# A change to a kernel

A Trainium2 kernel in Tile for eight cores. Each change is traced through the code before it is run; then its result is given, and at the end why.

## The inputs

From the reference program:

~~~python
D_MODEL = 1024
BATCH = 1
SEQ = 1024
DEPTH = 1
ATT_HEADS = 8
ATT_HEAD_DIM = 64
ATT_WIDTH = ATT_HEADS * ATT_HEAD_DIM
Q_BLOCK = 128
FORGET_BIAS_CENTER = 2.0
GM_GROUPS = 4
GM_GROUP_DIM = 128
GM_WIDTH = GM_GROUPS * GM_GROUP_DIM
GM_CHUNK = 128
PEER_HEADS = 8
PEER_KEY_DIM = 256
PEER_HALF = PEER_KEY_DIM // 2
N_KEYS = 128
N_EXPERTS = N_KEYS * N_KEYS
PEER_TOPK = 16
PEER_TOK_BLOCK = 128
IN_COLS = 3 * ATT_WIDTH + ATT_HEADS + 2 * GM_WIDTH + 2 * D_MODEL
SPLIT_POINTS = (ATT_WIDTH, 2 * ATT_WIDTH, 3 * ATT_WIDTH, 3 * ATT_WIDTH + ATT_HEADS,
                3 * ATT_WIDTH + ATT_HEADS + 2 * GM_WIDTH,
                3 * ATT_WIDTH + ATT_HEADS + 2 * GM_WIDTH + D_MODEL)
EPS = 1e-6
kernel_name = "fox_gmlp_peer_adaln_hybrid"
_drawn_inputs = setup_float32
def setup_float32(seed: int = 0) -> dict:
    key = jax.random.key(0)
    ks = jax.random.split(key, 20)
    nrm = jax.random.normal
    L, D = DEPTH, D_MODEL
    return {
        "x": nrm(ks[0], (BATCH, SEQ, D), jnp.float32),
        "c": nrm(ks[1], (BATCH, D), jnp.float32),
        "w_mod": nrm(ks[2], (L, D, 6 * D), jnp.float32) * (0.5 * D ** -0.5),
        "b_mod": nrm(ks[3], (L, 6 * D), jnp.float32) * 0.02,
        "norm1_g": 1.0 + 0.05 * nrm(ks[4], (L, D), jnp.float32),
        "w_in": nrm(ks[5], (L, D, IN_COLS), jnp.float32) * D ** -0.5,
        "b_forget": FORGET_BIAS_CENTER + 0.5 * nrm(ks[6], (L, ATT_HEADS), jnp.float32),
        "ln_v_g": 1.0 + 0.05 * nrm(ks[7], (L, GM_WIDTH), jnp.float32),
        "w_spatial": nrm(ks[8], (L, GM_GROUPS, GM_CHUNK, GM_CHUNK), jnp.float32) * GM_CHUNK ** -0.5,
        "b_spatial": 1.0 + 0.1 * nrm(ks[9], (L, GM_GROUPS, GM_CHUNK), jnp.float32),
        "w_branch_a": nrm(ks[10], (L, ATT_WIDTH, D), jnp.float32) * ATT_WIDTH ** -0.5,
        "w_branch_b": nrm(ks[11], (L, GM_WIDTH, D), jnp.float32) * GM_WIDTH ** -0.5,
        "w_out": nrm(ks[12], (L, D, D), jnp.float32) * D ** -0.5,
        "norm2_g": 1.0 + 0.05 * nrm(ks[13], (L, D), jnp.float32),
        "w_query": nrm(ks[14], (L, D, PEER_HEADS * PEER_KEY_DIM), jnp.float32) * D ** -0.5,
        "sub_keys": nrm(ks[15], (L, PEER_HEADS, 2, N_KEYS, PEER_HALF), jnp.float32) * PEER_HALF ** -0.5,
        "expert_u": nrm(ks[16], (L, N_EXPERTS, D), jnp.float32) * D ** -0.5,
        "expert_v": nrm(ks[17], (L, N_EXPERTS, D), jnp.float32) * PEER_HEADS ** -0.5,
        "final_g": 1.0 + 0.05 * nrm(ks[18], (D,), jnp.float32),
    }
def setup_float32(seed=0):
    import zlib
    import numpy as np
    out = dict(_drawn_inputs(seed))
    spreads = {}
    factors = {'b_mod': 3.358,
     'norm1_g': 4.522,
     'b_forget': 2.716,
     'ln_v_g': 8.0,
     'b_spatial': 4.318,
     'norm2_g': 14.066}
    for name, (base, spread) in spreads.items():
        noise = np.random.default_rng([zlib.crc32(name.encode()), seed]).standard_normal(out[name].shape)
        drawn = base * np.exp(spread * noise) if base else spread * noise
        out[name] = __import__('jax').numpy.asarray(drawn.astype(out[name].dtype))
    for name, factor in factors.items():
        out[name] = (out[name] * factor).astype(out[name].dtype)
    return out
def setup_inputs():
    return {k: jnp.asarray(v).astype(jnp.bfloat16) for k, v in setup_float32(0).items()}
~~~

## The kernel

This version passes the check below.

~~~python
from contextlib import ExitStack
import numpy as np
import ml_dtypes
import concourse.bass as bass
from concourse import mybir
AF = mybir.ActivationFunctionType
OP = mybir.AluOpType
AX = mybir.AxisListType
F32 = mybir.dt.float32
BF16 = mybir.dt.bfloat16
I32 = mybir.dt.int32
U16 = mybir.dt.uint16
PS = bass.MemoryType.PSUM
GROUPS = [list(range(8))]
EPS = 1e-6
CORES = ("core_a", "core_b", "hbm")
TC = 16
def input_shard_spec():
    return {
        "b_forget": (None, CORES),
        "expert_u": (None, CORES, None),
        "expert_v": (None, CORES, None),
    }
def _consts():
    bf = ml_dtypes.bfloat16
    ident = np.eye(128, dtype=np.float32)
    tri = np.triu(np.ones((128, 128), np.float32))
    neg = np.where(np.arange(128)[None, :] > np.arange(128)[:, None], -1e30, 0.0).astype(np.float32)
    mask = np.zeros((112, 8), np.float32)
    for r in range(24):
        mask[64 + r, r % 8] = 1.0
    for r in range(16):
        mask[96 + r, r % 8] = 1.0
    iota = np.tile(np.arange(128, dtype=np.int32), (128, 1))
    iob = np.repeat(np.arange(128, dtype=np.float32), TC)[None, :]
    return dict(
        identb=ident.astype(bf), identf=ident, tri=tri, neg=neg.astype(bf), negt=neg.T.astype(bf),
        mask=mask, iota=iota, iob=iob.astype(bf),
    )
def kernel(tc, ins, outs):
    nc = tc.nc
    out = outs[0]
    V, A, T, G, S = nc.vector, nc.scalar, nc.tensor, nc.gpsimd, nc.sync
    KB = 1024
    pid = nc.sync.partition_id()
    cd = {k: nc.inline_tensor(np.ascontiguousarray(v), name="k_" + k) for k, v in _consts().items()}
    with (
        tc.tile_pool(name="m", bufs=1) as m,
        tc.tile_pool(name="sm", bufs=1) as sm,
        tc.tile_pool(name="psum", bufs=1, space=PS) as psum,
    ):
        def at(kb, shape, dt, name, bufs=1):
            return m.tile(shape, dt, name=name, tag=name, offset=int(kb * KB), bufs=bufs)
        def ps1(shape, dt=F32, name="ps1"):
            return psum.tile(shape, dt, name=name, tag="b1", bufs=4)
        def ps2(shape, dt=F32, name="ps2"):
            return psum.tile(shape, dt, name=name, tag="b2", bufs=2)
        identb = sm.tile([128, 128], BF16, name="identb")
        identf = sm.tile([128, 128], F32, name="identf")
        iota = sm.tile([128, 128], I32, name="iota")
        mod_cols = sm.tile([128, 16], F32, name="mod_cols")
        ng = sm.tile([128, 72], BF16, name="ng")
        mhalf = sm.tile([128, 1], F32, name="mhalf")
        epst = sm.tile([128, 1], F32, name="epst")
        c_sb = sm.tile([128, 8], BF16, name="c_sb")
        bfor = sm.tile([128, 1], BF16, name="bfor")
        mask8 = sm.tile([112, 8], F32, name="mask8")
        tiles = (tc, ins, out, nc, pid, cd, at, ps1, ps2, m, sm)
        with tc.manual_schedule():
            _body(*tiles, identb, identf, iota, mod_cols, ng, mhalf, epst, c_sb, bfor, mask8)
def _body(tc, ins, out, nc, pid, cd, at, ps1, ps2, m, sm, identb, identf, iota, mod_cols, ng, mhalf, epst, c_sb, bfor,
          mask8):
    V, A, T, G, S = nc.vector, nc.scalar, nc.tensor, nc.gpsimd, nc.sync
    KB = 1024
    A.preload_act_table_set("natural_log_exp_and_others")
    S.dma_start(out=c_sb[:], in_=ins["c"][0, :].rearrange("(p k) -> p k", p=128))
    wmd = ins["w_mod"][0].rearrange("(p k) m -> p k m", p=128)
    w_mod1 = at(90, [128, 8, 256], BF16, "w_mod1")
    for k in range(0, 8, 4):
        S.dma_start(out=w_mod1[:, k:k + 4], in_=wmd[:, k:k + 4, bass.ds(pid * 256, 256)])
    S.dma_start(out=identb[:], in_=cd["identb"][:, :])
    ngr = at(59.5, [72, 128], BF16, "ngr")
    for w, g in enumerate((ins["norm1_g"][0, :], ins["norm2_g"][0, :], ins["final_g"][:])):
        S.dma_start(out=ngr[w * 8:w * 8 + 8, :], in_=g.rearrange("(k p) -> k p", p=128))
    S.dma_start(out=ngr[24:72, :], in_=ins["b_mod"][0, :].rearrange("(k p) -> k p", p=128))
    def ring(name):
        return m.tile([128, 1024], BF16, name=name, tag="ring", offset=122 * KB, bufs=8)
    xs = []
    wall = at(146, [128, 8, 577], BF16, "wall")
    w_in = ins["w_in"][0].rearrange("(k p) c -> p k c", p=128)
    def xload(b):
        xt = ring("xt")
        S.dma_start(out=xt[:], in_=ins["x"][0, b * 128:(b + 1) * 128, :])
        xs.append(xt)
    def wload(c0, c1, src):
        S.dma_start(out=wall[:, :, c0:c1], in_=w_in[:, :, bass.ds(src, c1 - c0)])
    for b in range(4):
        xload(b)
    wload(128, 192, pid * 64 + 1024)
    wload(192, 193, pid + 1536)
    wload(0, 64, pid * 64)
    wload(64, 128, pid * 64 + 512)
    for b in range(4, 8):
        xload(b)
    wload(193, 321, pid * 128 + 1544)
    A.dma_start(out=bfor[:], in_=ins["b_forget"][0:1, 0:1].broadcast_to([128, 1]))
    A.dma_start(out=identf[:], in_=cd["identf"][:, :])
    tri = at(6, [128, 128], F32, "tri")
    neg = at(4, [128, 128], BF16, "neg")
    negt = at(4.25, [128, 128], BF16, "negt")
    lng = at(6.5, [128, 512], BF16, "lng")
    wsp = at(7.5, [128, 4, 128], BF16, "wsp")
    bsp = at(8.5, [128, 4, 128], BF16, "bsp")
    S.dma_start(out=mask8[:], in_=cd["mask"][:, :])
    S.dma_start(out=tri[:], in_=cd["tri"][:, :])
    S.dma_start(out=neg[:], in_=cd["neg"][:, :])
    S.dma_start(out=negt[:], in_=cd["negt"][:, :])
    wload(321, 449, pid * 128 + 2568)
    wload(449, 577, pid * 128 + 3592)
    w_mod2 = at(106, [128, 8, 512], BF16, "w_mod2")
    S.dma_start(out=w_mod2[:], in_=wmd[:, :, bass.ds(pid * 512 + 2048, 512)])
    S.dma_start(out=wsp[:], in_=ins["w_spatial"][0].rearrange("g t s -> t g s"))
    S.dma_start(out=lng[:], in_=ins["ln_v_g"][0:1, :].broadcast_to([128, 512]))
    S.dma_start(out=bsp[:], in_=ins["b_spatial"][0:1].broadcast_to([128, 4, 128]))
    V.memset(mhalf[:], -0.5)
    V.memset(epst[:], EPS)
    qT = at(186.5, [112, 1024], BF16, "qT")
    kT = at(188.5, [112, 1024], BF16, "kT")
    vb = at(199.75, [128, 8, 65], BF16, "vb")
    one = sm.tile([128, 128], F32, name="one")
    lf = sm.tile([128, 9], F32, name="lf")
    cp = sm.tile([128, 88], BF16, name="cp")
    mp = sm.tile([128, 112], BF16, name="mp")
    G.memset(qT[64:96, :], -1.0)
    G.memset(kT[64:96, :], 0.0)
    G.memset(kT[96:112, :], 1.0)
    G.memset(vb[:, :, 64:65], 1.0)
    V.memset(one[:], 1.0)
    V.memset(lf[:, 0:1], 0.0)
    V.memset(cp[:], 0.0)
    V.memset(mp[:], 0.0)
    sc = sm.tile([128, 8], F32, name="sc")
    sil = sm.tile([128, 8], BF16, name="sil")
    A.activation(sc[:], c_sb[:], AF.Exp, scale=-1.0)
    V.tensor_scalar(sc[:], sc[:], 1.0, None, OP.add)
    V.reciprocal(sc[:], sc[:])
    V.tensor_tensor(sil[:], sc[:], c_sb[:], OP.mult)
    def modmm(n, w, cc, raw, sem):
        pm = ps1([128, n], name="pm")
        for j in range(n):
            for k in range(8):
                T.matmul(pm[:, j:j + 1], w[:, k, j * 128:(j + 1) * 128], sil[:, k:k + 1], start=k == 0, stop=k == 7)
        mine = sm.tile([128, n], F32, name="mine%d" % n)
        V.tensor_copy(mine[:], pm[:])
        inc = cc.remote_dma_broadcast_einops(raw[:], mine[:], remote_sem=sem, repeat="R p f -> S p R f")
        cc.wait_inc(sem, inc, acquire=[raw[:]])
    raw1, raw2 = [sm.tile([128, 8, n], F32, name="raw%d" % n) for n in (2, 4)]
    with tc.collective(replica_groups=GROUPS, shared_outs=[raw1[:]], sems=1) as cc:
        modmm(2, w_mod1, cc, raw1, cc.sems[0])
    mod2 = sm.tile([128, 32], F32, name="mod2")
    xT = at(74, [128, 8, 1024], BF16, "xT")
    ssq = sm.tile([128, 8], F32, name="ssq")
    rst = sm.tile([128, 8], F32, name="rst")
    a1 = sm.tile([128, 8], F32, name="a1")
    a2 = sm.tile([128, 8], F32, name="a2")
    shb = sm.tile([128, 8, 2], BF16, name="shb")
    wm = at(155.25, [128, 8, 577], BF16, "wm")
    def xtr(b):
        junk = at(190.5, [128, 1024], BF16, "junk")
        A.activation(junk[:], xs[b][:], AF.Square, accum_out=ssq[:, b:b + 1])
        pt = ps1([128, 8, 128], BF16, name="pt")
        for k in range(8):
            T.transpose(pt[:, k, :], xs[b][:, k * 128:(k + 1) * 128], identb[:])
        return pt
    def xev(b, pt):
        V.tensor_copy(xT[:, :, b * 128:(b + 1) * 128], pt[:])
    for b in range(4):
        xev(b, xtr(b))
    png = ps1([128, 72], BF16, name="png")
    T.transpose(png[:], ngr[:], identb[0:72, 0:72])
    V.tensor_copy(ng[:], png[:])
    V.tensor_tensor(mod_cols[:], raw1[:].rearrange("p r j -> p (r j)"), ng[:, 24:40], OP.add)
    V.scalar_tensor_tensor(a1[:], mod_cols[:, 8:16], 1.0, ng[:, 0:8], OP.add, OP.mult)
    V.tensor_copy(shb[:, :, 0], mod_cols[:, 0:8])
    V.tensor_tensor(shb[:, :, 1], mod_cols[:, 0:8], shb[:, :, 0], OP.subtract)
    for k in range(8):
        V.tensor_scalar(wm[:, k, 0:193], wall[:, k, 0:193], a1[:, k:k + 1], None, OP.mult)
    pwarm = ps1([128, 128], name="pwarm")
    for _ in range(16):
        T.matmul(pwarm[:], identb[:], identb[:], start=True, stop=True)
    pbv = ps1([128, 65], name="pbv")
    for k in range(8):
        for w in range(2):
            T.matmul(pbv[:], shb[:, k, w:w + 1].broadcast_to([128, 128]), wall[:, k, 128:193],
                     start=k + w == 0, stop=k + w == 8)
    pbq = ps1([128, 2], name="pbq")
    for k in range(8):
        T.matmul(pbq[:], wall[:, k, 0:128], shb[:, k, :], start=k == 0, stop=k == 7)
    vbias = sm.tile([128, 65], F32, name="vbias")
    biasq = sm.tile([128, 1], F32, name="biasq")
    bias3 = sm.tile([128, 3], F32, name="bias3")
    bq8 = sm.tile([128, 1], F32, name="bq8")
    fbias = sm.tile([128, 1], F32, name="fbias")
    pv = ps2([128, 8, 128], name="pv")
    def vmm_(b):
        for k in range(8):
            T.matmul(pv[:, b, 0:65], xT[:, k, b * 128:(b + 1) * 128], wm[:, k, 128:193], start=k == 0, stop=k == 7)
    pqs = []
    def qkmm(h, k0=0, k1=8):
        if k0 == 0:
            pqs.append(ps1([128, 512], name="pq"))
        for k in range(k0, k1):
            T.matmul(pqs[h][:], wm[:, k, 0:128], xT[:, k, h * 512:(h + 1) * 512], start=k == 0, stop=k == 7)
    pt = xtr(4)
    V.tensor_copy(vbias[:], pbv[:])
    V.tensor_reduce(biasq[:], pbq[:], AX.X, OP.add)
    xev(4, pt)
    V.tensor_tensor(fbias[:], vbias[:, 64:65], bfor[:], OP.add)
    V.tensor_scalar(bq8[:], biasq[:], 0.125, None, OP.mult)
    for b in range(2):
        vmm_(b)
    xev(5, xtr(5))
    for b in range(2, 4):
        vmm_(b)
    xev(6, xtr(6))
    vmm_(4)
    vmm_(5)
    xev(7, xtr(7))
    A.activation(rst[:], ssq[:], AF.Ln, scale=1.0 / 1024, bias=epst[:])
    A.activation(rst[:], rst[:], AF.Exp, scale=-0.5)
    vmm_(6)
    vmm_(7)
    rhl = sm.tile([128, 8, 2], BF16, name="rhl")
    V.tensor_copy(rhl[:, :, 0], rst[:])
    V.tensor_tensor(rhl[:, :, 1], rst[:], rhl[:, :, 0], OP.subtract)
    for k in range(3):
        A.activation(wm[:, k, 193:321], wall[:, k, 193:321], AF.Copy, scale=a1[:, k:k + 1])
    for k in range(8):
        G.tensor_scalar(wm[:, k, 321:577], wall[:, k, 321:577], a1[:, k:k + 1], None, OP.mult)
    keysT = at(0, [128, 16, 128], BF16, "keysT")
    def keys_tr(l8):
        pk = ps2([128, 8, 128], BF16, name="pk")
        for n in range(8):
            T.transpose(pk[:, n, :], kn[:, l8 * 8 + n, :], identb[:])
        A.copy(keysT[:].rearrange("d l (a j) -> d j l a", j=16)[:, l8 * 8:l8 * 8 + 8],
               pk[:].rearrange("d j (l a) -> d j l a", a=8))
    uT = at(10, [128, 8, 2048], BF16, "uT")
    uns = {}
    def uload(e):
        uns[e] = ring("un")
        return S.dma_start(out=uns[e][:], in_=ins["expert_u"][0, e * 128:(e + 1) * 128, :])
    def after(late, early):
        tc.add_manual_dep(late.ins, early.ins.name, mybir.DependencyInfo(
            mybir.DependencyClass.Sync, mybir.DependencyReason.DATA), reason="issue order of loads and exchanges")
    def utr(e, eng, big=False):
        pu = (ps2 if big else ps1)([128, 8, 128], BF16, name="pu")
        for k in range(8):
            T.transpose(pu[:, k, :], uns[e][:, k * 128:(k + 1) * 128], identb[:])
        if eng is A:
            A.copy(uT[:, :, e * 128:(e + 1) * 128], pu[:])
        elif eng is V:
            V.tensor_copy(uT[:, :, e * 128:(e + 1) * 128], pu[:])
        else:
            return pu
    kn = at(98, [128, 16, 128], BF16, "kn")
    S.dma_start(out=kn[:], in_=ins["sub_keys"][0].rearrange("h p (a j) d -> (h p a) j d", j=16))
    for e in range(8):
        uload(e)
    wb = at(138, [128, 4, 1024], BF16, "wb")
    S.dma_start(out=wb[:], in_=ins["w_branch_b"][0].rearrange("(k p) m -> p k m", p=128))
    wa = at(90, [128, 4, 1024], BF16, "wa")
    S.dma_start(out=wa[:], in_=ins["w_branch_a"][0].rearrange("(k p) m -> p k m", p=128))
    x_own = at(180.5, [128, 1024], BF16, "x_own")
    S.dma_start(out=x_own[:], in_=ins["x"][0, bass.ds(pid * 128, 128), :])
    wo = at(106, [128, 8, 1024], BF16, "wo")
    wod = ins["w_out"][0].rearrange("(k p) m -> p k m", p=128)
    S.dma_start(out=wo[:, 0:4], in_=wod[:, 0:4])
    S.dma_start(out=wo[:, 4:8], in_=wod[:, 4:8])
    prb = ps2([128, 8, 128], name="prb")
    for b in range(8):
        for w in range(2):
            T.matmul(prb[:, b, :], rhl[:, b, w:w + 1].broadcast_to([128, 128]), identb[:], start=w == 0, stop=w == 1)
    rb = at(182.5, [128, 1024], F32, "rb")
    qkmm(0, 0, 4)
    vt = at(195, [128, 8, 65], F32, "vt")
    fl = sm.tile([128, 8], F32, name="fl")
    nab = sm.tile([128, 8], F32, name="nab")
    lex = sm.tile([128, 8], F32, name="lex")
    V.tensor_tensor(fl[:], pv[:, :, 64], rst[:], OP.mult)
    V.tensor_scalar(fl[:], fl[:], fbias[:], None, OP.add)
    V.scalar_tensor_tensor(nab[:], fl[:], -1.0, fl[:], OP.mult, OP.min)
    A.activation(nab[:], nab[:], AF.Exp)
    A.activation(nab[:], nab[:], AF.Ln, bias=1.0)
    A.copy(rb[:].rearrange("p (b t) -> p b t", b=8), prb[:])
    for k in range(3, 8):
        A.activation(wm[:, k, 193:321], wall[:, k, 193:321], AF.Copy, scale=a1[:, k:k + 1])
    V.tensor_tensor(vt[:], pv[:, :, 0:65], rst[:].unsqueeze(2).broadcast_to([128, 8, 65]), OP.mult)
    V.scalar_tensor_tensor(lf[:, 1:9], fl[:], 0.0, nab[:], OP.min, OP.subtract)
    V.tensor_tensor_scan(lex[:], one[:, 0:8], lf[:, 0:8], 0.0, OP.mult, OP.add)
    V.tensor_tensor(vb[:, :, 0:64], vt[:, :, 0:64], vbias[:, 0:64].unsqueeze(1).broadcast_to([128, 8, 64]), OP.add)
    pc = ps1([128, 8], name="pc")
    T.matmul(pc[:], tri[:], lf[:, 1:9], start=True, stop=False)
    T.matmul(pc[:], one[:], lex[:], start=False, stop=True)
    qkmm(0, 4)
    qkmm(1, 0, 3)
    def qk_evac(h):
        hs = slice(h * 512, (h + 1) * 512)
        qk = at(170.5, [128, 512], F32, "qk", bufs=2)
        V.tensor_tensor(qk[:], pqs[h][:], rb[:, hs], OP.mult)
        A.activation(qT[0:64, hs], qk[0:64, :], AF.Identity, scale=0.125, bias=bq8[0:64, :])
        A.activation(kT[0:64, hs], qk[64:128, :], AF.Identity, bias=biasq[64:128, :])
    zs = at(164.5, [128, 8, 128], BF16, "zs")
    zgs = [at(166.5 + 2 * n, [128, 8, 128], BF16, "zg%d" % n) for n in range(2)]
    def zmm(n, h, pz=None):
        ks = range(8) if pz is None else range(4, 8)
        if pz == "first":
            ks = range(4)
        if pz in (None, "first"):
            pz = ps1([128, 512], name="pz")
        for k in ks:
            T.matmul(pz[:], wm[:, k, 193 + n * 128:321 + n * 128], xT[:, k, h * 512:(h + 1) * 512],
                     start=k == 0, stop=k == 7)
        return pz
    zts = {}
    def zcopy(h, pz):
        zts[h] = at(66 + 2 * h, [128, 512], F32, "zt0%d" % h)
        A.copy(zts[h][:], pz[:])
    def zevac(n, h, pz):
        zt = at(70, [128, 512], F32, "zt", bufs=2)
        V.tensor_tensor(zt[:], pz[:], rb[:, h * 512:(h + 1) * 512], OP.mult)
        return A.activation(zgs[n - 1][:, h * 4:(h + 1) * 4, :], zt[:].rearrange("p (b t) -> p b t", b=4), AF.Identity,
                     bias=bias3[:, n:n + 1])
    r1 = sm.tile([128, 8], F32, name="r1")
    r2 = sm.tile([128, 8], F32, name="r2")
    V.tensor_copy(cp[:, 64:72], pc[:])
    V.tensor_tensor(r1[:], pc[:], cp[:, 64:72], OP.subtract)
    V.tensor_copy(cp[:, 72:80], r1[:])
    V.tensor_tensor(r2[:], r1[:], cp[:, 72:80], OP.subtract)
    V.tensor_copy(cp[:, 80:88], r2[:])
    qk_evac(0)
    pct = ps1([88, 128], BF16, name="pct")
    T.transpose(pct[:], cp[:], identb[:])
    qkmm(1, 3)
    def cumrows(hf):
        ms = slice(4 * hf, 4 * hf + 4)
        V.tensor_tensor(kT[64:88, hf * 512:(hf + 1) * 512].rearrange("p (b k) -> p b k", b=4),
                        pct[64:88, :].unsqueeze(1).broadcast_to([24, 4, 128]),
                        mask8[64:88, ms].unsqueeze(2).broadcast_to([24, 4, 128]), OP.mult)
    cumrows(0)
    qk_evac(1)
    cumrows(1)
    mxs = sm.tile([128, 8], F32, name="mxs")
    mres = sm.tile([128, 8], F32, name="mres")
    pT = at(190.5, [128, 36, 128], BF16, "pT")
    off = {}
    o = 0
    for hf in range(2):
        for j in range(4 * hf + 4):
            off[hf, j] = o
            o += hf * 4 + 4 - max(j, hf * 4)
    def smm(i):
        n = (i + 1) * 128
        sp = ps2([128, 1024], name="sp")
        for c0 in range(0, n, 512):
            c1 = min(n, c0 + 512)
            last = c1 == n
            T.matmul(sp[:, c0:c1], qT[0:88, i * 128:n], kT[0:88, c0:c1], start=True, stop=not last)
            if last:
                T.matmul(sp[:, i * 128:n], identb[:], neg[:], start=False, stop=True)
        return sp
    def smx(i, sp):
        V.tensor_reduce(mxs[:, i:i + 1], sp[:, 0:(i + 1) * 128], AX.X, OP.max, negate=True)
    def mparts(hf):
        ms = slice(4 * hf, 4 * hf + 4)
        V.tensor_copy(mp[:, 96 + 4 * hf:100 + 4 * hf], mxs[:, ms])
        V.tensor_tensor(mres[:, ms], mxs[:, ms], mp[:, 96 + 4 * hf:100 + 4 * hf], OP.subtract)
        V.tensor_copy(mp[:, 104 + 4 * hf:108 + 4 * hf], mres[:, ms])
        pmt = ps1([112, 128], BF16, name="pmt")
        T.transpose(pmt[:], mp[:], identb[:])
        return pmt
    def mrows(hf, pmt):
        V.tensor_tensor(qT[96:112, hf * 512:hf * 512 + 512].rearrange("p (b k) -> p b k", b=4),
                        pmt[96:112, :].unsqueeze(1).broadcast_to([16, 4, 128]),
                        mask8[96:112, 4 * hf:4 * hf + 4].unsqueeze(2).broadcast_to([16, 4, 128]), OP.mult)
    def pexp(hf, j):
        q0 = max(j * 128, hf * 512)
        n = hf * 512 + 512 - q0
        st_ = ps1([128, 512], name="st_")
        diag = j >= 4 * hf
        T.matmul(st_[:, 0:n], kT[:, j * 128:(j + 1) * 128], qT[:, q0:q0 + n], start=True, stop=not diag)
        if diag:
            T.matmul(st_[:, 0:128], identb[:], negt[:], start=False, stop=True)
        o = off[hf, j]
        A.activation(pT[:, o:o + n // 128, :], st_[:, 0:n].rearrange("p (b q) -> p b q", q=128), AF.Exp)
    yT = at(151, [128, 1024], BF16, "yT")
    def pvy(hf):
        py = ps1([128, 4, 128], name="py")
        for i in range(4 * hf, 4 * hf + 4):
            for j in range(i + 1):
                T.matmul(py[:, i % 4, 0:65], pT[:, off[hf, j] + i - max(j, 4 * hf), :], vb[:, j, :],
                         start=j == 0, stop=j == i)
        return py
    def yout(hf, py):
        rs = sm.tile([128, 4], F32, name="rs", tag="rs", bufs=2)
        ysc = at(153, [128, 4, 2, 64], BF16, "ysc", bufs=2)
        V.reciprocal(rs[:], py[:, :, 64])
        V.tensor_tensor(ysc[:], py[:, :, 0:64].unsqueeze(2).broadcast_to([128, 4, 2, 64]),
                        rs[:].unsqueeze(2).unsqueeze(3).broadcast_to([128, 4, 2, 64]), OP.mult)
        pyt = ps1([128, 4, 128], BF16, name="pyt")
        for i in range(4):
            T.transpose(pyt[:, i, :], ysc[:, i].rearrange("t w d -> t (w d)"), identb[:])
        return V.tensor_copy(yT[:, hf * 512:(hf + 1) * 512].rearrange("p (b q) -> p b q", b=4), pyt[:])
    zr = at(170.5, [128, 8, 128], BF16, "zr")
    zgr = [at(172.5 + 2 * n, [128, 8, 128], BF16, "zgr%d" % n) for n in range(2)]
    ya = at(102, [128, 8, 128], BF16, "ya")
    yp = at(104, [128, 4, 128], BF16, "yp")
    A.preload_act_table_set("exp_and_others")
    exchanges = ExitStack()
    cc = exchanges.enter_context(tc.collective(
        replica_groups=GROUPS, shared_outs=[t[:] for t in (zr, ya, zgr[0], zgr[1], raw2)], sems=5))
    sps = [smm(0), smm(1)]
    pbc = ps1([128, 3, 2], name="pbc")
    for n, c0 in enumerate((193, 321, 449)):
        for k in range(8):
            T.matmul(pbc[:, n, :], wall[:, k, c0:c0 + 128], shb[:, k, :], start=k == 0, stop=k == 7)
    smx(0, sps[0])
    sp2 = smm(2)
    smx(1, sps[1])
    sp3 = smm(3)
    smx(2, sp2)
    sp4 = smm(4)
    smx(3, sp3)
    sp5 = smm(5)
    pmt = mparts(0)
    pz00 = zmm(0, 0, "first")
    smx(4, sp4)
    mrows(0, pmt)
    smx(5, sp5)
    smx(6, smm(6))
    for j in range(4):
        pexp(0, j)
    smx(7, smm(7))
    zcopy(0, zmm(0, 0, pz00))
    pyA = pvy(0)
    pmt = mparts(1)
    mrows(1, pmt)
    modmm(4, w_mod2, cc, raw2, cc.sems[4])
    for j in range(6):
        pexp(1, j)
    pz01 = zmm(0, 1, "first")
    for j in range(6, 8):
        pexp(1, j)
    yout(0, pyA)
    pyB = pvy(1)
    pus = [utr(0, None, True)]
    zcopy(1, zmm(0, 1, pz01))
    y_done = yout(1, pyB)
    pus.append(utr(1, None, True))
    for h in range(2):
        V.tensor_tensor(zts[h][:], zts[h][:], rb[:, h * 512:(h + 1) * 512], OP.mult)
    V.tensor_reduce(bias3[:], pbc[:], AX.X, OP.add)
    for h in range(2):
        A.activation(zs[:, h * 4:(h + 1) * 4, :], zts[h][:].rearrange("p (b t) -> p b t", b=4), AF.Gelu_apprx_tanh,
                     bias=bias3[:, 0:1])
    g1row = at(176.5, [128, 1024], F32, "g1row")
    for e in range(8, 10):
        d = uload(e)
        if e == 8:
            after(d, y_done)
    wqs = []
    wqd = ins["w_query"][0].rearrange("(k p) m -> p k m", p=128)
    def wqload(n):
        w = at(42 + 8 * n, [128, 8, 512], BF16, "wq%d" % n)
        wqs.append(w)
        return [S.dma_start(out=w[:, k:k + 4], in_=wqd[:, k:k + 4, n * 512:(n + 1) * 512]) for k in (0, 4)]
    rv = sm.tile([128, 1], F32, name="rv")
    st = sm.tile([128, 6], F32, name="st")
    mv = sm.tile([128, 2], F32, name="mv")
    vl = at(146, [128, 512], F32, "vl")
    vl2 = at(148, [128, 512], BF16, "vl2")
    wsT = at(105, [128, 4, 128], BF16, "wsT")
    a2a = "R p (S f) -> S p R f"
    inc1 = cc.remote_dma_broadcast_einops(ya[:], yT[:], remote_sem=cc.sems[1], rearrange=a2a)
    inc0 = cc.remote_dma_broadcast_einops(
        zr[:], zs[:].rearrange("p r t -> p (r t)"), remote_sem=cc.sems[0], rearrange=a2a)
    cc.wait_inc(cc.sems[0], inc0, acquire=[zr[:]])
    g0_done = zevac(1, 0, zmm(1, 0))
    after(wqload(0)[0], g0_done)
    for e in range(2):
        V.tensor_copy(uT[:, :, e * 128:(e + 1) * 128], pus[e][:])
    pw = ps1([128, 4, 128], BF16, name="pw")
    for g in range(4):
        T.transpose(pw[:, g, :], wsp[:, g, :], identb[:])
    V.tensor_tensor(wsT[:], pw[:], tri[:].unsqueeze(1).broadcast_to([128, 4, 128]), OP.mult)
    zevac(1, 1, zmm(1, 1))
    inc2 = cc.remote_dma_broadcast_einops(
        zgr[0][:], zgs[0][:].rearrange("p r t -> p (r t)"), remote_sem=cc.sems[2], rearrange=a2a)
    V.tensor_tensor(mod2[:], raw2[:].rearrange("p r j -> p (r j)"), ng[:, 40:72], OP.add)
    V.scalar_tensor_tensor(a2[:], mod2[:, 16:24], 1.0, ng[:, 8:16], OP.add, OP.mult)
    pz20 = zmm(2, 0)
    mdram = nc.dram_tensor("mod_scratch", [8, 128], F32)
    grow = at(50, [8, 128], F32, "grow")
    pg = ps1([8, 128], name="pg")
    T.transpose(pg[:], mod2[:, 0:8], identf[:])
    A.activation(grow[:], pg[:], AF.Copy, scale=0.5)
    S.dma_start(out=mdram[:, :], in_=grow[:])
    S.dma_start(out=g1row[:], in_=mdram[:, :].rearrange("r f -> (r f)").unsqueeze(0).broadcast_to([128, 1024]))
    pvv = ps1([128, 4, 128], BF16, name="pvv")
    for g in range(4):
        T.transpose(pvv[:, g, :], zr[:, 4 + g, :], identb[:])
    V.bn_stats(st[:], pvv[:].rearrange("p g t -> p (g t)"))
    V.bn_aggr(mv[:], st[:])
    V.tensor_scalar(rv[:], mv[:, 1:2], EPS, None, OP.add)
    G.tensor_tensor(rv[:], rv[:], mhalf[:], OP.pow)
    cc.wait_inc(cc.sems[1], inc1, acquire=[ya[:]])
    for w in range(2):
        V.tensor_copy(yp[64 * w:64 * w + 64], ya[64 * w:64 * w + 64].rearrange("p (n w) t -> p n w t", w=2)[:, :, w, :])
    zevac(2, 0, pz20)
    V.tensor_scalar(vl[:], pvv[:].rearrange("p g t -> p (g t)"), mv[:, 0:1], rv[:], OP.subtract, OP.mult)
    V.tensor_tensor(vl2[:], vl[:], lng[:], OP.mult)
    g_done = zevac(2, 1, zmm(2, 1))
    inc3 = cc.remote_dma_broadcast_einops(
        zgr[1][:], zgs[1][:].rearrange("p r t -> p (r t)"), remote_sem=cc.sems[3], rearrange=a2a)
    cc.wait_inc(cc.sems[2], inc2, acquire=[zgr[0][:]])
    cc.wait_inc(cc.sems[3], inc3, acquire=[zgr[1][:]])
    exchanges.close()
    after(wqload(1)[1], g_done)
    wqload(2)
    wqload(3)
    gts = [at(160.5 + 4 * n, [128, 8, 128], F32, "gt%d" % n) for n in range(2)]
    for n in range(2):
        A.activation(gts[n][:], zgr[n][:], AF.Tanh, scale=0.5)
    pmx = ps1([128, 4, 128], name="pmx")
    for g in range(4):
        T.matmul(pmx[:, g, :], vl2[:, g * 128:(g + 1) * 128], wsT[:, g, :], start=True, stop=True)
    ybf = at(158.5, [128, 4, 128], F32, "ybf")
    ybT = at(149, [128, 4, 128], BF16, "ybT")
    V.tensor_tensor(ybf[:], pmx[:], bsp[:], OP.add)
    V.tensor_tensor(ybT[:], ybf[:], zr[:, 0:4, :], OP.mult)
    ma = at(186.5, [128, 8, 128], F32, "ma")
    mb = at(182.5, [128, 8, 128], F32, "mb")
    mgT = at(190.5, [128, 8, 128], BF16, "mgT")
    pa = ps2([128, 8, 128], name="pa")
    for n in range(8):
        for k in range(4):
            T.matmul(pa[:, n, :], wa[:, k, n * 128:(n + 1) * 128], yp[:, k, :], start=k == 0, stop=k == 3)
    pbs = [ps1([128, 4, 128], name="pb") for _ in range(2)]
    for n in range(8):
        for k in range(4):
            T.matmul(pbs[n // 4][:, n % 4, :], wb[:, k, n * 128:(n + 1) * 128], ybT[:, k, :], start=k == 0, stop=k == 3)
    V.scalar_tensor_tensor(ma[:], gts[0][:], 1.0, pa[:], OP.add, OP.mult)
    for h in range(2):
        n = slice(4 * h, 4 * h + 4)
        V.scalar_tensor_tensor(mb[:, n], gts[1][:, n, :], 1.0, pbs[h][:], OP.add, OP.mult)
        V.tensor_tensor(mgT[:, n], ma[:, n], mb[:, n], OP.add)
    utr(2, A, True)
    utr(3, A, True)
    h2T = at(4, [128, 8, 128], BF16, "h2T")
    x1 = at(6, [128, 1024], F32, "x1")
    ss2 = sm.tile([128, 2], F32, name="ss2")
    rs2 = sm.tile([128, 1], F32, name="rs2")
    t1 = at(192.5, [128, 1024], F32, "t1")
    pos = [ps1([128, 512], name="po") for _ in range(2)]
    for k0 in (0, 4):
        for h in range(2):
            for k in range(k0, k0 + 4):
                T.matmul(pos[h][:], mgT[:, k, :], wo[:, k, h * 512:(h + 1) * 512], start=k == 0, stop=k == 7)
    for h in range(2):
        hs = slice(h * 512, (h + 1) * 512)
        V.tensor_tensor(t1[:, hs], pos[h][:], g1row[:, hs], OP.mult)
        V.tensor_tensor(x1[:, hs], t1[:, hs], x_own[:, hs], OP.add)
        jk = at(164.5, [128, 512], BF16, "jk")
        A.activation(jk[:], x1[:, hs], AF.Square, accum_out=ss2[:, h:h + 1])
    keys_tr(0)
    keys_tr(1)
    pus = [utr(e, None) for e in (4, 5)]
    S.dma_start(out=iota[:], in_=cd["iota"][:, :])
    iob = at(186.5, [128, 128, TC], BF16, "iob")
    S.dma_start(out=iob[:].rearrange("p i t -> p (i t)"), in_=cd["iob"][0:1, :].broadcast_to([128, 128 * TC]))
    V.tensor_tensor(rs2[:], ss2[:, 0:1], ss2[:, 1:2], OP.add)
    V.tensor_scalar(rs2[:], rs2[:], 1.0 / 1024, EPS, OP.mult, OP.add)
    G.tensor_tensor(rs2[:], rs2[:], mhalf[:], OP.pow)
    V.tensor_copy(uT[:, :, 4 * 128:5 * 128], pus[0][:])
    xn2 = at(197, [128, 1024], BF16, "xn2")
    V.tensor_scalar(xn2[:], x1[:], rs2[:], None, OP.mult)
    phs = [ps1([128, 4, 128], BF16, name="ph") for _ in range(2)]
    for k in range(8):
        T.transpose(phs[k // 4][:, k % 4, :], xn2[:, k * 128:(k + 1) * 128], identb[:])
    for k in range(4):
        V.tensor_scalar(h2T[:, k, :], phs[0][:, k, :], a2[:, k:k + 1], mod2[:, 8 + k:9 + k], OP.mult, OP.add)
    for k in range(4, 8):
        h2_done = A.activation(h2T[:, k, :], phs[1][:, k - 4, :], AF.Identity, scale=a2[:, k:k + 1],
                               bias=mod2[:, 8 + k:9 + k])
    A.copy(uT[:, :, 5 * 128:6 * 128], pus[1][:])
    for e in range(10, 14):
        d = uload(e)
        if e == 10:
            after(d, h2_done)
    h2all = at(74, [128, 8, 8, 128], BF16, "h2all")
    with tc.collective(replica_groups=GROUPS, shared_outs=[h2all[:]], sems=1) as cc:
        inc = cc.remote_dma_broadcast_einops(
            h2all[:].rearrange("p r k t -> p r (k t)"), h2T[:].rearrange("p k t -> p (k t)"),
            remote_sem=cc.sems[0], repeat="R p f -> S p R f")
        cc.wait_inc(cc.sems[0], inc, acquire=[h2all[:]])
    acts = [at(90 + 16 * ch, [128, 16, 8, 64], BF16, "act%d" % ch) for ch in range(2)]
    units = [(e, ch) for ch in range(2) for e in range(16)]
    def unit(n):
        for e, ch in units[:n]:
            cs = slice(ch * 64, ch * 64 + 64)
            pe = ps1([128, 8, 64], name="pe")
            for k in range(8):
                T.matmul(pe[:], uT[:, k, e * 128:(e + 1) * 128], h2all[:, :, k, cs], start=k == 0, stop=k == 7)
            A.activation(acts[ch][:, e], pe[:], AF.Gelu_apprx_tanh)
        del units[:n]
    top = at(190.5, [128, 16, 16], F32, "top")
    qhl = {}
    def query(l4):
        pq2 = ps1([128, 4, 128], name="pq2")
        for n in range(4):
            l = l4 * 4 + n
            for k in range(8):
                T.matmul(pq2[:, n, :], wqs[l4][:, k, n * 128:(n + 1) * 128], h2T[:, k, :], start=k == 0, stop=k == 7)
        qh = at(162.5, [128, 4, 128], BF16, "qh", bufs=4)
        ql = at(166.5, [128, 4, 128], BF16, "ql", bufs=4)
        A.copy(qh[:], pq2[:])
        V.tensor_tensor(ql[:], pq2[:], qh[:], OP.subtract)
        qhl[l4] = qh, ql
    def score(l8):
        sk = at(170.5, [128, 8, 128], F32, "sk", bufs=2)
        psc = ps2([128, 8, 128], name="psc")
        for n in range(8):
            qh, ql = qhl[(l8 * 8 + n) // 4]
            T.matmul(psc[:, n, :], qh[:, n % 4, :], keysT[:, l8 * 8 + n, :], start=True, stop=False)
            T.matmul(psc[:, n, :], ql[:, n % 4, :], keysT[:, l8 * 8 + n, :], start=False, stop=True)
        V.scalar_tensor_tensor(sk[:].bitcast(I32), psc[:].bitcast(I32), -128,
                               iota[:].unsqueeze(1).broadcast_to([128, 8, 128]), OP.bitwise_and, OP.bitwise_or)
        return sk
    def topk(l8, sk):
        ls = range(8)
        for n in ls:
            V.max(top[:, l8 * 8 + n, 0:8], sk[:, n, :])
        for n in ls:
            V.match_replace(sk[:, n, :], top[:, l8 * 8 + n, 0:8], sk[:, n, :], -3e38)
        for n in ls:
            V.max(top[:, l8 * 8 + n, 8:16], sk[:, n, :])
    x1h = at(192.5, [128, 1024], BF16, "x1h")
    x1l = at(194.5, [128, 1024], BF16, "x1l")
    A.copy(x1h[:], x1[:])
    V.tensor_tensor(x1l[:], x1[:], x1h[:], OP.subtract)
    for l4 in range(4):
        query(l4)
    s0 = score(0)
    s1 = score(1)
    topk(0, s0)
    topk(1, s1)
    for e in range(14, 16):
        uload(e)
    x1T = at(0, [128, 8, 128], F32, "x1T")
    utr(6, A)
    px = ps2([128, 8, 128], name="px")
    for k in range(8):
        T.matmul(px[:, k, :], x1h[:, k * 128:(k + 1) * 128], identb[:], start=True, stop=False)
        T.matmul(px[:, k, :], x1l[:, k * 128:(k + 1) * 128], identb[:], start=False, stop=True)
    A.copy(x1T[:], px[:])
    for n in range(8):
        if n == 0:
            utr(7, A)
        utr(8 + n, A)
        unit(1)
    top4 = top[:].rearrange("t (h p) a -> t h p a", p=2)
    it = at(191.5, [128, 16, 16], I32, "it")
    it4 = it[:].rearrange("t (h p) a -> t h p a", p=2)
    topi = top[:].bitcast(I32).rearrange("t (h p) a -> t h p a", p=2)
    V.tensor_scalar(it4[:, :, 0, :], topi[:, :, 0, :], 127, 7, OP.bitwise_and, OP.logical_shift_left)
    V.tensor_scalar(it4[:, :, 1, :], topi[:, :, 1, :], 127, None, OP.bitwise_and)
    cand = at(192.5, [128, 8, 50], F32, "cand")
    cidx = at(194.25, [128, 8, 50], I32, "cidx")
    off_ = 0
    for a0, nb in ((0, 16), (1, 8), (2, 5), (3, 4), (4, 3), (5, 2), (6, 2), (7, 2)):
        o = slice(off_, off_ + nb)
        V.tensor_tensor(cand[:, :, o], top4[:, :, 1, 0:nb],
                        top4[:, :, 0, a0:a0 + 1].broadcast_to([128, 8, nb]), OP.add)
        V.tensor_tensor(cidx[:, :, o], it4[:, :, 1, 0:nb],
                        it4[:, :, 0, a0:a0 + 1].broadcast_to([128, 8, nb]), OP.bitwise_or)
        off_ += nb
    o = slice(off_, off_ + 8)
    V.tensor_tensor(cand[:, :, o], top4[:, :, 0, 8:16], top4[:, :, 1, 0:1].broadcast_to([128, 8, 8]), OP.add)
    V.tensor_tensor(cidx[:, :, o], it4[:, :, 0, 8:16], it4[:, :, 1, 0:1].broadcast_to([128, 8, 8]), OP.bitwise_or)
    assert off_ + 8 == 50
    m1 = sm.tile([128, 8, 8], F32, name="m1")
    m2 = sm.tile([128, 8, 8], F32, name="m2")
    tmp = at(196, [128, 8, 50], F32, "tmp")
    ex = at(197.75, [128, 8, 50], F32, "ex")
    for h in range(8):
        V.max(m1[:, h, :], cand[:, h, :])
    V.tensor_tensor(ex[:], cand[:], m1[:, :, 0:1].broadcast_to([128, 8, 50]), OP.subtract)
    A.activation(ex[:], ex[:], AF.Exp)
    for h in range(8):
        V.match_replace(tmp[:, h, :], m1[:, h, :], cand[:, h, :], -3e38)
    for h in range(8):
        V.max(m2[:, h, :], tmp[:, h, :])
    unit(4)
    V.tensor_tensor(tmp[:], cand[:], m2[:, :, 7:8].broadcast_to([128, 8, 50]), OP.is_ge)
    V.tensor_tensor(ex[:], ex[:], tmp[:], OP.mult)
    zz = sm.tile([128, 8], F32, name="zz")
    V.tensor_reduce(zz[:], ex[:], AX.X, OP.add)
    V.reciprocal(zz[:], zz[:])
    key = at(192.5, [128, 8, 50], F32, "key")
    keyh = key[:].bitcast(BF16).rearrange("t h (c two) -> t h c two", two=2)
    keyu = key[:].bitcast(U16).rearrange("t h (c two) -> t h c two", two=2)
    V.tensor_tensor(keyh[:, :, :, 1], ex[:], zz[:].unsqueeze(2).broadcast_to([128, 8, 50]), OP.mult)
    V.tensor_copy(keyu[:, :, :, 0], cidx[:])
    ww = at(190.5, [128, 8, 16], F32, "ww")
    for h in range(8):
        V.max(ww[:, h, 0:8], key[:, h, :])
    for h in range(8):
        V.match_replace(key[:, h, :], ww[:, h, 0:8], key[:, h, :], -1.0)
    for h in range(8):
        V.max(ww[:, h, 8:16], key[:, h, :])
    wi = ww[:].rearrange("t h a -> t (h a)").bitcast(I32)
    ij = at(191.5, [128, 2, 128], I32, "ij")
    sl = at(196, [128, 3, 128], BF16, "sl")
    V.tensor_scalar(ij[:, 0, :], wi, 7, 127, OP.logical_shift_right, OP.bitwise_and)
    V.tensor_scalar(ij[:, 1, :], wi, 127, None, OP.bitwise_and)
    V.tensor_copy(sl[:, 0:2, :], ij[:])
    V.tensor_copy(sl[:, 2, :], ww[:].rearrange("t h a -> t (h a)").bitcast(BF16).rearrange(
        "t (s two) -> t s two", two=2)[:, :, 1])
    psl = ps1([128, 3, 128], BF16, name="psl")
    for n in range(3):
        T.transpose(psl[:, n, :], sl[:, n, :], identb[:])
    slT = at(197.75, [128, 3, 128], BF16, "slT")
    V.tensor_copy(slT[:], psl[:])
    unit(1)
    vv0 = at(154, [128, 16, 512], BF16, "vv0")
    vsrc = ins["expert_v"][0].rearrange("(e p) d -> p e d", p=128)
    grecv = at(122, [128, 2, 8, 16, 64], BF16, "grecv")
    gsend = at(42, [128, 2, 128, 64], BF16, "gsend")
    for n in range(4):
        d = S.dma_start(out=vv0[:, n * 4:n * 4 + 4], in_=vsrc[:, n * 4:n * 4 + 4, 0:512])
        if n == 0:
            after(d, h2_done)
    for ch in range(2):
        for t0 in range(0, 64, TC):
            ts = slice(ch * 64 + t0, ch * 64 + t0 + TC)
            ohi = at(170.5, [128, 128, TC], BF16, "ohi", bufs=2)
            ohj = at(178.5, [128, 128, TC], BF16, "ohj", bufs=2)
            V.tensor_tensor(ohj[:], slT[:, 1, ts].unsqueeze(1).broadcast_to([128, 128, TC]), iob[:], OP.is_equal)
            V.tensor_tensor(ohi[:], slT[:, 0, ts].unsqueeze(1).broadcast_to([128, 128, TC]), iob[:], OP.is_equal)
            V.tensor_tensor(ohi[:], ohi[:], slT[:, 2, ts].unsqueeze(1).broadcast_to([128, 128, TC]), OP.mult)
            for t1_ in range(0, TC, 8):
                pgm = ps2([128, 8, 128], name="pgm")
                for t in range(8):
                    T.matmul(pgm[:, t, :], ohj[:, :, t1_ + t], ohi[:, :, t1_ + t], start=True, stop=True)
                A.copy(gsend[:, ch, :, t0 + t1_:t0 + t1_ + 8].rearrange("p i t -> p t i"), pgm[:])
            unit(1 + (t0 // TC) % 2)
        with tc.collective(replica_groups=GROUPS, shared_outs=[grecv[:, ch]], sems=1) as cc:
            inc = cc.remote_dma_broadcast_einops(
                grecv[:, ch].rearrange("p r i t -> p r (i t)"),
                gsend[:, ch].rearrange("p i t -> p (i t)"),
                remote_sem=cc.sems[0], rearrange="R p (S f) -> S p R f")
            cc.wait_inc(cc.sems[0], inc, acquire=[grecv[:, ch]])
    def gmul(ch):
        for e in range(16):
            V.tensor_tensor(acts[ch][:, e], acts[ch][:, e], grecv[:, ch, :, e, :], OP.mult)
    gmul(0)
    dfg = at(198.5, [128, 8, 128], BF16, "dfg")
    V.tensor_tensor(dfg[:], identb[:].unsqueeze(1).broadcast_to([128, 8, 128]),
                    ng[:, 16:24].unsqueeze(2).broadcast_to([128, 8, 128]), OP.mult)
    unit(99)
    gmul(1)
    vv1 = at(10, [128, 16, 512], BF16, "vv1")
    for n in range(4):
        S.dma_start(out=vv1[:, n * 4:n * 4 + 4], in_=vsrc[:, n * 4:n * 4 + 4, 512:1024])
    chunks = ((0, 64, 170.5, 42, 190.5), (64, 40, 181.5, 50, 192.5), (104, 24, 178.5, 55, 194))
    outv = out[0].rearrange("(r p) d -> p r d", p=128)
    x2s, yos = {}, {}
    def vmm(c, ks):
        t0, tn, pkb = chunks[c][:3]
        if 0 in ks:
            parts[c] = at(pkb, [128, 8, 8, tn], BF16, "part%d" % c)
        for k in ks:
            vvd, k0 = (vv0, k * 128) if k < 4 else (vv1, k * 128 - 512)
            po2 = ps1([128, 8, tn], name="po2")
            for e in range(16):
                T.matmul(po2[:], vvd[:, e, k0:k0 + 128], acts[t0 // 64][:, e, :, t0 % 64:t0 % 64 + tn], start=e == 0, stop=e == 15)
            A.activation(parts[c][:, :, k, :], po2[:], AF.Copy, scale=mod2[:, 24 + k:25 + k])
    recvs = [at(chunks[c][3], [128, 8, 8, chunks[c][1]], BF16, "recv%d" % c) for c in range(3)]
    yalls = [at((74, 58, 26)[c], [chunks[c][1], 8, 1024], BF16, "yall%d" % c) for c in range(3)]
    rinc, yinc = {}, {}
    def vsend(cc, c):
        rinc[c] = cc.remote_dma_broadcast_einops(
            recvs[c][:].rearrange("p r k t -> p r (k t)"), parts[c][:].rearrange("p s k t -> p (s k t)"),
            remote_sem=cc.sems[c], rearrange="R p (S f) -> S p R f")
    def vwait(cc, c):
        cc.wait_inc(cc.sems[c], rinc[c], acquire=[recvs[c][:]])
    def ysend(cc, c):
        yinc[c] = cc.remote_dma_broadcast_einops(
            yalls[c][:], yos[c][:], remote_sem=cc.sems[3 + c], repeat="R p f -> S p R f")
    def ywait(cc, c):
        t0, tn = chunks[c][:2]
        cc.wait_inc(cc.sems[3 + c], yinc[c], acquire=[yalls[c][:]])
        S.dma_start(out=outv[t0:t0 + tn], in_=yalls[c][:])
    def resid(c):
        t0, tn, _, _, kb = chunks[c]
        ts = slice(t0, t0 + tn)
        x2 = at(kb, [128, 8, tn], F32, "x2_%d" % c)
        x2b = at((6, 7, 7.75)[c], [128, 8, tn], BF16, "x2b%d" % c)
        sq = at((8.25, 9.25, 194.75)[c], [128, 8, tn], BF16, "sq%d" % c)
        if c < 2:
            V.tensor_reduce(x2[:], recvs[c][:].rearrange("p r k t -> p k t r"), AX.X, OP.add)
            V.tensor_tensor(x2[:], x2[:], x1T[:, :, ts], OP.add)
        else:
            pr = ps1([128, 8, tn], name="pr")
            for r in range(8):
                T.matmul(pr[:], identb[:], recvs[c][:, r], start=r == 0, stop=r == 7)
            V.tensor_tensor(x2[:], pr[:], x1T[:, :, ts], OP.add)
        if c < 2:
            V.tensor_copy(x2b[:], x2[:])
        else:
            A.copy(x2b[:], x2[:])
        V.tensor_tensor(sq[:], x2[:], x2[:], OP.mult)
        x2s[c] = x2b, sq
    def final(c):
        t0, tn = chunks[c][:2]
        x2b, sq = x2s[c]
        yo = at((186.5, 188.5, 170.5)[c], [tn, 1024], BF16, "yo%d" % c)
        rs3 = sm.tile([tn, 1], F32, name="rs3_%d" % c)
        pss = ps1([tn, 1], name="pss")
        for k in range(8):
            T.matmul(pss[:], sq[:, k, :], oneb[:], start=k == 0, stop=k == 7)
        pyos = [ps1([tn, 4, 128], name="pyo") for _ in range(2)]
        for k in range(8):
            T.matmul(pyos[k // 4][:, k % 4, :], x2b[:, k, :], dfg[:, k, :], start=True, stop=True)
        V.tensor_scalar(rs3[:], pss[:], 1.0 / 1024, EPS, OP.mult, OP.add)
        G.tensor_tensor(rs3[:], rs3[:], mhalf[0:tn], OP.pow)
        V.tensor_scalar(yo[:, 0:512].rearrange("t (k d) -> t k d", k=4), pyos[0][:], rs3[:], None, OP.mult)
        A.activation(yo[:, 512:1024].rearrange("t (k d) -> t k d", k=4), pyos[1][:], AF.Copy, scale=rs3[:])
        yos[c] = yo
    parts = {}
    oneb = sm.tile([128, 1], BF16, name="oneb")
    V.memset(oneb[:], 1.0)
    with tc.collective(replica_groups=GROUPS, shared_outs=[q[:] for q in recvs + yalls], sems=6) as cc:
        vmm(0, range(8))
        vsend(cc, 0)
        vwait(cc, 0)
        vmm(1, range(5))
        resid(0)
        final(0)
        ysend(cc, 0)
        vmm(1, range(5, 8))
        vsend(cc, 1)
        ywait(cc, 0)
        vwait(cc, 1)
        vmm(2, range(5))
        resid(1)
        vmm(2, (5,))
        final(1)
        ysend(cc, 1)
        vmm(2, (6, 7))
        vsend(cc, 2)
        ywait(cc, 1)
        vwait(cc, 2)
        resid(2)
        final(2)
        ysend(cc, 2)
        ywait(cc, 2)
~~~

## The check

Each version is built for the chip and then run in the instruction-level simulator with its race detector on. The run must end, and the outputs must be finite and agree with the reference within bounds. A version can fail by a data race, a semaphore race, a deadlock, NaN or inf, wrong values, a read of memory that it has not written, or a refusal by the build. The simulator fills memory that was never written with NaN and refuses most reads of bytes that still belong to an earlier tile. Tile gives a tile its slot at its first write; tiles of one tag take their slots in the order in which the code first writes them, while other ready work may be reordered; a deadlock over slots is found when the kernel is built. The race detector takes semaphore waits and drains, with what follows from them, as order. Queue order serves between TensorE's matmuls and transposes, except in the row-tile case below; on another engine it does not order a compute instruction's write after an earlier compute instruction's read, whatever the distance. It also counts as data races, when nothing orders them, two engines on one PSUM bank and 32-partition quadrant, reads included; two matmuls from different row tiles of one tiling mode into one bank and quadrant; and two Pool instructions in which different Q7 cores both read or both write the same 16 partitions, the cores being counted from each operand's start partition. A wait on an engine's compute instruction covers its earlier compute instructions. Most reads of SBUF or PSUM bytes last written under another tensor's name are refused, padding included.

## Change 1, to the kernel above

~~~diff
--- before.py
+++ after.py
@@ -486,6 +486,7 @@
     cc.wait_inc(cc.sems[0], inc0, acquire=[zr[:]])
     g0_done = zevac(1, 0, zmm(1, 0))
     after(wqload(0)[0], g0_done)
+    wqload(1)
     for e in range(2):
         V.tensor_copy(uT[:, :, e * 128:(e + 1) * 128], pus[e][:])
     pw = ps1([128, 4, 128], BF16, name="pw")
@@ -499,12 +500,10 @@
     V.scalar_tensor_tensor(a2[:], mod2[:, 16:24], 1.0, ng[:, 8:16], OP.add, OP.mult)
     pz20 = zmm(2, 0)
     mdram = nc.dram_tensor("mod_scratch", [8, 128], F32)
-    grow = at(50, [8, 128], F32, "grow")
+    grow = sm.tile([8, 128], F32, name="grow")
     pg = ps1([8, 128], name="pg")
     T.transpose(pg[:], mod2[:, 0:8], identf[:])
     A.activation(grow[:], pg[:], AF.Copy, scale=0.5)
-    S.dma_start(out=mdram[:, :], in_=grow[:])
-    S.dma_start(out=g1row[:], in_=mdram[:, :].rearrange("r f -> (r f)").unsqueeze(0).broadcast_to([128, 1024]))
     pvv = ps1([128, 4, 128], BF16, name="pvv")
     for g in range(4):
         T.transpose(pvv[:, g, :], zr[:, 4 + g, :], identb[:])
@@ -524,8 +523,10 @@
     cc.wait_inc(cc.sems[2], inc2, acquire=[zgr[0][:]])
     cc.wait_inc(cc.sems[3], inc3, acquire=[zgr[1][:]])
     exchanges.close()
-    after(wqload(1)[1], g_done)
+    d = S.dma_start(out=mdram[:, :], in_=grow[:])
+    after(d, g_done)
     wqload(2)
+    S.dma_start(out=g1row[:], in_=mdram[:, :].rearrange("r f -> (r f)").unsqueeze(0).broadcast_to([128, 1024]))
     wqload(3)
     gts = [at(160.5 + 4 * n, [128, 8, 128], F32, "gt%d" % n) for n in range(2)]
     for n in range(2):
@@ -730,7 +731,7 @@
         T.transpose(psl[:, n, :], sl[:, n, :], identb[:])
     slT = at(197.75, [128, 3, 128], BF16, "slT")
     V.tensor_copy(slT[:], psl[:])
-    unit(1)
+    unit(2)
     vv0 = at(154, [128, 16, 512], BF16, "vv0")
     vsrc = ins["expert_v"][0].rearrange("(e p) d -> p e d", p=128)
     grecv = at(122, [128, 2, 8, 16, 64], BF16, "grecv")
~~~

### Trace

1. Hunks in order.
 - `wqload(1)` is called right after `after(wqload(0)[0], g0_done)`. It makes two S loads into `wq1` at 50 KB, `[128, 8, 512]` BF16, 8 KiB, bytes 50–58 KB.
 - `grow` moves from offset 50 to the `sm` pool, 512 bytes per partition. Its store to `mdram` and the `g1row` load leave this place.
 - After `exchanges.close()`, the late `wqload(1)` and its dependency go. The `mdram` store is issued there and tied to `g_done`, and the `g1row` load sits between `wqload(2)` and `wqload(3)`.
 - `unit(1)` after `slT` becomes `unit(2)`.

2. Does the earlier `wq1` hit live bytes? Neighbours are `uT` (10 + 32 = 42), `wq0` 42–50, `wq2` 58–66 with `ngr` at 59.5, then `zt00` and `zt01` at 66 and 68, and `zt` at 70. Nothing else written so far lies in 50–58, since `grow` has left. The later users, `gsend` at 42, `recv1` at 50 and `recv2` at 55, come after the `query` matmuls that read `wqs`. The bytes are free.

3. Does the `sm` pool still fit? The highest manual tile is `vb`: 199.75·1024 = 204544, plus 8·65·2 = 1040, gives 205584, or 205600 padded. The `sm` tiles padded to 32 bytes:
 - first ten: 1664
 - `one`, `lf`, `cp`, `mp`: 992
 - `sc`, `sil`, both `mine`: 128
 - `raw1`, `raw2`: 192
 - `mod2`: 128
 - `ssq`, `rst`, `a1`, `a2`, `shb`: 160
 - `vbias`: 288
 - four bias columns: 128
 - `rhl`, `fl`, `nab`, `lex`: 128
 - `r1`, `r2`, `mxs`, `mres`: 128
 - `rs` twice: 64
 - `rv`, `st`, `mv`, `ss2`, `rs2`: 160
 - `m1`, `m2`: 512
 - `zz`, three `rs3`, `oneb`: 160

 That is 4832. With `grow` it is 5344, and 205600 + 5344 = 210944. The Trainium skill's SBUF page puts usable space on trn2 at about 208 KiB, so about 1,900 bytes remain.

4. Is `grow` written before it is read, under that name? `A.activation(grow[:], pg[:], AF.Copy, scale=0.5)` fills all 8 × 128 elements, and the store reads the same tile. The store also waits on `g_done`, an A compute instruction issued later than this activation, and a wait on an engine's compute instruction covers its earlier compute instructions. Nothing rewrites `grow`.

5. Can the `g1row` load overtake the `mdram` store, with `wqload(2)` now between? For a DMA that reads what an earlier one wrote, queue placement gives no order: the skill's DMA page says a dependent DMA must wait for the first one's completion semaphore. Tile tracks the read after write on `mdram` and emits that wait. Two loads in between write `wq2` only and leave that dependency intact. The pair stays store first, load second.

6. Is `g1row` ready for its reader? `V.tensor_tensor(t1[:, hs], pos[h][:], g1row[:, hs], OP.mult)` comes later in the program, so V waits on the load. Bytes 176.5–180.5 lie between `zgr1` (174.5–176.5) and `x_own` (180.5); delaying the load meets no other owner.

7. Was the removed `after(wqload(1)[1], g_done)` protecting something? Behind it on S came `wq3` at 66–74, over `zt00`, `zt01` and both `zt` slots. The last `zt` read is A's in `zevac(2, 1, ...)`, which is `g_done` itself. The new store waits on `g_done` and precedes `wqload(2)` and `wqload(3)` on S, so `wq3` is still issued after that read. V's writes of `zt` precede A's reads.

8. Can S block for ever? `wq1` follows `wq0`, which waits on `g0_done`; that depends on `zr` and matmuls, not on later S work. The store waits on `g_done`, whose producers `zmm(2, 1)`, V and A need nothing from `wq1`, `mdram` or `g1row`. For its data `g1row` waits only on the store. No cycle forms.

9. Counts for `unit`: eight single calls give 8, then 4 gives 12, and 2 gives 14 (`e` = 12, 13). The loops add 1, 2, 1, 2 per half: 20, then 26. `unit(99)` takes 6, total 32. `utr(12)` and `utr(13)` ran in the n = 4 and 5 trips, so `uT` is written. Index 16, the first of `acts[1]` (106–122), now falls in the second trip instead of the third; its old owner `wo` was last read by the `po` matmuls. `pe` rotates in tag `b1` after `psl`, which `slT` has drained; each `pe` is freed by its own Gelu. `gmul(0)` still follows all 16 units of half 0.

10. No fault was found. The riskiest access is the `g1row` read of `mdram`, closed by the tracked dependency on the store; next is `wq3` over `zt`, closed by `after(d, g_done)`. The forecast is a pass.

Verdict before the run: it passes the check (chance of passing: 92 in 100).

### Result

The version passed the check.

## Why change 1 passed

A near version deadlocked:

~~~text
concourse.bass_interp.DeadlockException: Deadlock detected!
Tile grow_912 (needed by I-915, InstActivation from kernel.py::506) is waiting for a slot of tag 'grow' (without tag= or offset=, a tile's tag is its name) of pool 'm' (bufs=1); live tiles on the bytes of that tag's free slots: wq1_877.
Tile pu_1054 (needed by I-1055, InstMatmult from kernel.py::258) is waiting for a slot of tag 'b2' of pool 'psum' (bufs=2); all of that tag's slots are held by pa_972, pu_1044.
If the tiles on a line above must be live at the same time, raise bufs= for their tag or give some of them another tag.
[cut]
~~~

From that version to this one:

~~~diff
--- before.py
+++ after.py
@@ -501,5 +501,5 @@
     pz20 = zmm(2, 0)
     mdram = nc.dram_tensor("mod_scratch", [8, 128], F32)
-    grow = at(50, [8, 128], F32, "grow")
+    grow = sm.tile([8, 128], F32, name="grow")
     pg = ps1([8, 128], name="pg")
     T.transpose(pg[:], mod2[:, 0:8], identf[:])
~~~

The weakest place is bytes 50–58 KB. The new call `wqload(1)` writes `wq1` there before `A.activation(grow[:], pg[:], AF.Copy, scale=0.5)`. `wq1` stays live until `query(1)` has read it. That query needs `h2T`, half of which A writes later in its own program order.

In the near version `grow` was still `at(50, [8, 128], F32, "grow")`. Its first write therefore needed bytes that `wq1` could give up only after work behind that same write. The message names exactly this: `grow_912`, needed by I-915, waits on "live tiles on the bytes of that tag's free slots: wq1_877". The second line, `pu_1054` waiting for `b2`, is likely a consequence: `pa` and `pu` wait for A's tanh and copies queued behind I-915.

The only line that differs, `grow = sm.tile([8, 128], F32, name="grow")`, gives `grow` its own 512 bytes and breaks the cycle. In the kernel before the change, the shared bytes were safe because `grow` was written and stored before `wqload(1)`.

The rule, that a tile takes its bytes at its first write and an overlapping tile waits for release, comes from the check's text and the message. The build finds the near version's cycle, so nothing reaches a chip.

The trace in hindsight. Step 2 decided it: nothing else live lies in 50–58 KB "since `grow` has left". It did not say that keeping `grow` there would deadlock. Step 3's sums recount: 4832, 5344 and 210944, with about 1,900 bytes left. Step 9's recount too: 8, 12, 14, 20, 26, 32.

One attribution is too narrow, in step 10: `wq3` over `zt`, "closed by `after(d, g_done)`". That call does make S wait for A's last read of `zt`, but Tile's own release of `zt` would hold the write without it. One statement is false, in step 8: that `g0_done` "depends on `zr` and matmuls". `cc.wait_inc(cc.sems[0], inc0, acquire=[zr[:]])` holds no engine; it makes later accesses of `zr` wait, and `zevac(1, 0, zmm(1, 0))` touches no `zr`. Both conclusions stand.

The pass settles the doubts on the delayed `g1row` load, on space and on `unit(2)`.

To carry over. When a load into a fixed-offset tile is moved earlier, check each tile at overlapping bytes whose first write now comes after it, and ask whether the loaded tile's last reader depends on that write.
